# A change to a kernel

A Trainium2 kernel in Tile. Each change is traced through the code before it is run; then its result is given, and at the end why.

## The inputs

From the reference program:

~~~python
D_MODEL = 1024
BATCH = 1
SEQ = 512
DEPTH = 2
HEAD_DIM = 64
A_WIDTH = D_MODEL // 2
A_HEADS = A_WIDTH // HEAD_DIM
CHUNK = 128
B_WIDTH = D_MODEL // 2
CONV_WIDTH = 31
IN_WIDTH = 2 * A_WIDTH + 2 * B_WIDTH
ATTN_HEADS = D_MODEL // HEAD_DIM
DILATED_PATTERNS = ((128, 1), (512, 4), (2048, 16))
BLOCK = 128
ROPE_THETA = 10000.0
D_FF = 2816
FFN_CONV_WIDTH = 3
EPS = 1e-6
NEG = -1e30
NSA_Q_HEADS = 6
NSA_KV_HEADS = 2
NSA_HPG = NSA_Q_HEADS // NSA_KV_HEADS
NSA_WIDTH = NSA_Q_HEADS * HEAD_DIM
N_BRANCH = 3
NSA_KV_COLS = N_BRANCH * 2 * NSA_KV_HEADS * HEAD_DIM
CMP_BLOCK = 32
CMP_STRIDE = 16
CMP_HIDDEN = 64
SEL_BLOCK = 64
SEL_TOP_N = 16
WINDOW = 512
FORCE_SCORE = 1.0e4
GLA_HEADS = 6
GLA_DK = 32
GLA_DV = 64
GLA_WIDTH = GLA_HEADS * GLA_DV
GLA_GATE_RANK = 16
GLA_GATE_NORM = 16.0
GLA_CHUNK = 64
POOL_WINDOWS = (2, 4, 8, 16)
POOL_GROUPS = 4
POOL_GROUP = 64
POOL_WIDTH = POOL_GROUPS * POOL_GROUP
MIX_WIDTH = NSA_WIDTH + GLA_WIDTH + POOL_WIDTH
D_FF_2 = 4 * D_MODEL
def setup_inputs(seed=0):
    out = dict(first_inputs(seed))
    for name, value in second_inputs(seed + 1).items():
        if name != "x":
            out[name + "_2"] = value
    return out
def setup_inputs(seed=0):
    import zlib
    import numpy as np
    out = dict(_drawn_inputs(seed))
    spreads = {}
    factors = {'even_norm_g': 2.928,
     'even_b_in': 2.966,
     'even_v_ln_g': 8.0,
     'even_v_ln_b': 8.0,
     'even_b_s': 5.792,
     'even_conv_ln_g': 4.707,
     'even_conv_ln_b': 5.315,
     'odd_norm_g': 8.0,
     'ffn_norm_g': 2.909,
     'ffn_conv_b': 2.888,
     'cmp_pos_2': 22.687,
     'gla_b_gate_2': 8.0,
     'gla_norm_g_2': 23.32,
     'pool_scale_2': 22.406,
     'cmp_w1_2': 2.687}
    for name, (base, spread) in spreads.items():
        noise = np.random.default_rng([zlib.crc32(name.encode()), seed]).standard_normal(out[name].shape)
        drawn = base * np.exp(spread * noise) if base else spread * noise
        out[name] = jnp.asarray(drawn.astype(out[name].dtype))
    for name, factor in factors.items():
        out[name] = (out[name] * factor).astype(out[name].dtype)
    return out
~~~

## The kernel

This version passes the check below. Parts that the changes do not touch are left out, as marked.

~~~python
from collections import deque
from contextlib import ExitStack
import numpy as np
import concourse.bass as bass
import concourse.tile as tile
from concourse import mybir
from concourse._compat import with_exitstack
F32 = mybir.dt.float32
F32R = mybir.dt.float32r
AF = mybir.ActivationFunctionType
OP = mybir.AluOpType
S = 512
D = 1024
NT = 4
FF = 2816
FG1 = [(0, 11), (11, 22)]
FG2 = [(0, 11), (11, 22), (22, 32)]
ALPHA = 4.0 ** 0.25
BIG = 1.0e30
DUMP = None
def _seq_down(n):
    s = [(m, k) for m in (0, 1) for k in range(n - 1)]
    s += [(0, n - 1), (1, n - 1)]
    return s + [(m, k) for m in range(2, 8) for k in range(n)]
def _seq_out(early, late):
    s = [(m, k) for m in range(4) for k in early]
    s += [(m, k) for m in range(4) for k in late]
    return s + [(m, k) for m in range(4, 8) for k in early + late]
SEQ_EOUT = _seq_out([0, 1, 2, 3], [4, 5, 6, 7])
SEQ_WO = _seq_out([0, 1, 2, 3, 4, 5], [6, 7])
SEQ_OUT2 = _seq_out([0, 1, 6, 7], [3, 4, 5, 2])
_NQ, _NKV, _GATE, _GQ, _GK, _GV, _GLR, _GOG, _PU = 0, 384, 1152, 1170, 1362, 1554, 1938, 1954, 2338
def _r(a, n):
    return list(range(a, a + n))
# ... lines 35 to 41 left out
T_CMPK, T_CMPV, T_SLCK, T_WINK, T_Q, T_GQA, T_GKA, T_GB, T_PU, T_OG = 0, 1, 2, 3, 4, 7, 8, 9, 10, 12
def _rope_order(base):
    o = []
    for h in range(2):
        b = base + 64 * h
        o += _r(b, 16) + _r(b + 32, 16) + _r(b + 16, 16) + _r(b + 48, 16)
    return o
def _pack(w, pieces, per):
    out = []
    for i in range(0, len(pieces), per):
        out.append(np.concatenate([w[k * 128:(k + 1) * 128][:, cols] for k, cols in pieces[i:i + per]], axis=1))
    width = max(b.shape[1] for b in out)
    res = np.zeros((len(out), 128, width), w.dtype)
    for i, b in enumerate(out):
        res[i, :, :b.shape[1]] = b
    return res
def _sel(c):
    return slice(c[0], c[-1] + 1) if c == list(range(c[0], c[-1] + 1)) else c
def _weights(inp):
    segs = []
    def add(name, w, pieces, per=8):
        pieces = [(k, _sel(c)) for k, c in pieces]
        w = np.asarray(w)
        width = w[:1][:, pieces[0][1]].shape[1]
        segs.append((name, _pack(w, pieces, per), width, per, len(pieces)))
    def cols(m):
        return _r(m * 128, 128)
# ... lines 69 to 74 left out
    def ffn(l):
        up, dn = inp["ffn_w_up"][l], inp["ffn_w_down"][l]
        for g, (a, b) in enumerate(FG1):
            add(f"up{l}{g}", up, [(k, _r(FF * s + 128 * j, 128)) for j in range(a, b) for s in range(2) for k in K8])
            add(f"dn{l}{g}", dn, [(a + k, cols(m)) for m, k in _seq_down(b - a)])
# ... lines 80 to 100 left out
    def add(name, a):
        nonlocal n
        a = np.ascontiguousarray(a, dtype=np.float32)
        where[name] = n
        parts.append(a)
        n += a.shape[1]
    def cm(v):
        return np.asarray(v).reshape(-1, 128).T
    def pad(a):
        z = np.zeros((128, a.shape[1]), np.float32)
        z[:a.shape[0]] = a
        return z
# ... lines 113 to 122 left out
    for l in range(2):
        add(f"fw{l}", np.asarray(inp["ffn_conv_w"][l]).T.reshape(44, 128, 3).transpose(1, 0, 2).reshape(128, 132))
        add(f"fb{l}", cm(inp["ffn_conv_b"][l]))
        bg = np.asarray(inp["gla_b_gate_2"][l])
        add(f"bgA{l}", bg[:128, None])
        add(f"bgB{l}", np.concatenate([bg[128:], bg[128:]])[:, None])
        add(f"gg{l}", cm(inp["gla_norm_g_2"][l]))
        add(f"ps{l}", cm(inp["pool_scale_2"][l]))
        for nm in ("ln1_g", "ln1_b", "ln2_g", "ln2_b"):
            add(f"{nm}{l}", cm(inp[nm + "_2"][l]))
    add("eps6", np.full((128, 1), 1e-6))
    add("eps5", np.full((128, 1), 1e-5))
    sg = np.full((128, 1), 1.0 / 16.0)
    sg[64:] = -1.0 / 16.0
    add("sgn", sg)
    iw = np.zeros((128, 2))
    iw[:64, 0], iw[64:, 0], iw[:64, 1], iw[64:, 1] = 1 / 2, 1 / 4, 1 / 8, 1 / 16
    add("iw", iw)
    t = np.arange(16)
    ic = np.zeros((128, 2, 16))
    for g, wd in enumerate((2, 4, 8, 16)):
        ic[64 * (g % 2):64 * (g % 2) + 64, g // 2] = 1.0 / np.minimum(t + 1, wd)
    add("ic", ic.reshape(128, 32))
    return np.concatenate(parts, axis=1), where
def _rope_tab(theta_inv, rows_x1, rows_x2):
    ang = (np.arange(S, dtype=np.float32)[:, None] * theta_inv[None, :]).astype(np.float32)
    cos, sin = np.cos(ang).astype(np.float32), np.sin(ang).astype(np.float32)
    c, s = np.ones((128, S), np.float32), np.zeros((128, S), np.float32)
    for h in range(2):
        for i in range(len(theta_inv)):
            a, b = 64 * h + rows_x1[i], 64 * h + rows_x2[i]
            c[a], c[b] = cos[:, i], cos[:, i]
            s[a], s[b] = sin[:, i], -sin[:, i]
    return np.stack([c, s])
def _tables():
    half = np.arange(32, dtype=np.float32)
    inv1 = np.float32(10000.0) ** (-half / np.float32(32))
    r1 = [(i if i < 16 else 16 + i) for i in range(32)]
    r2 = [r + 16 for r in r1]
    rope1 = _rope_tab(inv1.astype(np.float32), r1, r2)
    h8 = np.arange(8, dtype=np.float32)
    inv2 = np.float32(500000.0) ** (-h8 * np.float32(2.0) / np.float32(16))
    rope2 = _rope_tab(inv2.astype(np.float32), list(range(8)), list(range(8, 16)))
    i = np.arange(128)[:, None]
    j = np.arange(128)[None, :]
    def lnc(d):
        dist = d * 128 + i - j
        c = ((dist >= 0) & (dist <= 128)).astype(int) + ((dist >= 0) & (dist % 4 == 0)) + ((dist >= 0) & (dist % 16 == 0))
        return np.where(c > 0, 8.0 * np.log(np.maximum(c, 1)), -BIG)
    m1 = np.concatenate([lnc(2), lnc(2), lnc(1), lnc(0)], axis=1)
    tri = np.where(j <= i, 0.0, -BIG)
    m2 = np.concatenate([np.zeros((128, 384)), tri], axis=1)
    tok = np.arange(S).reshape(4, 128)
    n = np.arange(31)
    mc = np.where((16 * n + 31)[None, None, :] <= tok[:, :, None], 0.0, -BIG)
    mcmp = np.full((128, 4, 32), -BIG)
    mcmp[:, :, :31] = mc.transpose(1, 0, 2)
    misc = np.concatenate([
        np.eye(128), np.ones((128, 128)), np.kron(np.eye(2), np.ones((64, 64))),
        mcmp.reshape(128, 128),
        (j >= i).astype(np.float64),
        np.tile((np.arange(64)[None, :] >= np.arange(64)[:, None]).astype(np.float64), (2, 1)),
    ], axis=1)
    sc = np.ones((128, S))
    sc[:, ::64] = 0.0
    tabs = np.stack([rope1[0], rope1[1], rope2[0], rope2[1], m1, m2, sc]).astype(np.float32)
    return tabs, misc.astype(np.float32)
def pack(inp):
    inp = {k: np.asarray(v) for k, v in inp.items()}
    arrays = {}
    segs = _weights(inp)
    for name, a, *_ in segs:
        arrays["w_" + name] = a
    arrays["xT"] = np.ascontiguousarray(inp["x"][0].T.reshape(8, 128, S))
    cols, where = _columns(inp)
    arrays["cols"] = cols
    arrays["tabs"], arrays["misc"] = _tables()
    arrays["wsT"] = inp["even_w_s"][0].transpose(2, 0, 1).reshape(128, 1024)
    rows = np.stack([inp["even_b_in"][0][512:1024], inp["even_v_ln_g"][0], inp["even_v_ln_b"][0]])
    arrays["vrows"] = rows
    arrays["b_s"] = inp["even_b_s"][0]
    arrays["cw1"] = inp["cmp_w1_2"].reshape(2, 2, 16, 128, 64).transpose(0, 1, 3, 2, 4).reshape(2, 2, 128, 1024)
    arrays["cw2"] = inp["cmp_w2_2"]
    arrays["cpos"] = inp["cmp_pos_2"].reshape(2, 2, 16, 128).transpose(0, 1, 3, 2)
    g2 = inp["gla_w_gate2_2"]
    arrays["wg2"] = np.concatenate([g2, g2[:, :, 128:]], axis=2)
    arrays["pw"] = inp["pool_w_2"]
    plan = [(name, width, per, n) for name, _, width, per, n in segs]
    return {k: np.ascontiguousarray(v) for k, v in arrays.items()}, plan, where
@with_exitstack
def tile_kernel(ctx, tc, aps, out, plan, where, dump=None):
    nc = tc.nc
    V, A, G, T = nc.vector, nc.scalar, nc.gpsimd, nc.tensor
    ctx.enter_context(tc.manual_schedule())
    res = ctx.enter_context(tc.tile_pool(name="res", bufs=1))
    pp = ctx.enter_context(tc.tile_pool(name="pp", bufs=1, space=bass.MemoryType.PSUM))
    def f(ap):
        return ap.bitcast(F32)
    def page(name, n=512, dt=F32):
        return res.tile([128, n], dt, name=name)
    NSTG, NHI, LD, LS = 4, 3, 4, 1
    stg = [page(f"stg{i}", 1024) for i in range(NSTG)]
    wlo = [page(f"wlo{i}", 1024, F32R) for i in range(NHI)]
    whi = [page(f"whi{i}", 1024, F32R) for i in range(NHI)]
    X = [page(f"x{i}") for i in range(8)]
    XH, XL, MH, ML = {}, {}, {}, {}
    cst = res.tile([128, aps["cols"].shape[1]], F32, name="cst")
    misc = res.tile([128, aps["misc"].shape[1]], F32, name="misc")
    rope_c, rope_s, mask = page("rope_c"), page("rope_s"), page("mask")
    rstd, sqacc = page("rstd"), page("sqacc")
    small = page("small", 64)
    NSCR = 54
    scr = deque(range(NSCR))
    slot, names = {}, [0]
    def new_page(dt):
        i = scr.popleft()
        names[0] += 1
        p = res.tile([128, 512], dt, name=f"pg{names[0]}", tag=f"pg{i}")
        slot[id(p)] = (i, p)
        return p
    banks = deque(pp.tile([128, 512], F32, name=f"bank{i}") for i in range(8))
    ident = misc[:, 0:128]
    ones = misc[:, 128:256]
    bones = misc[:, 256:384]
    mcmp = misc[:, 384:512].rearrange("p (i n) -> p i n", i=4)
    tri_st = misc[:, 512:640]
    tri64 = misc[:, 640:704]
    def col(name, i=0):
        return cst[:, where[name] + i:where[name] + i + 1]
    done = set()
    fast, slow, wait = [], [], deque()
    MAXSLOW = [2]
    def spawn(g):
        fast.append(g)
    def queue(g):
        wait.append(g)
    def step(lst):
        for g in list(lst):
            try:
                next(g)
            except StopIteration:
                lst.remove(g)
    def pump():
        step(fast)
        while wait and len(slow) < MAXSLOW[0]:
            slow.append(wait.popleft())
        step(slow)
    def drain():
        n = 0
        while fast or slow or wait:
            pump()
            n += 1
            assert n < 100000, "stuck"
    def until(*flags):
        while not all(f in done for f in flags):
            yield
    def need(flag):
        n = 0
        while flag not in done:
            pump()
            n += 1
            assert n < 100000, f"stuck on {flag}"
    def take(n, dt=F32):
        while len(scr) < n:
            yield
        return [new_page(dt) for _ in range(n)]
    def grab(n, dt=F32):
        k = 0
        while len(scr) < n:
            pump()
            k += 1
            assert k < 100000, "no page"
        return [new_page(dt) for _ in range(n)]
    def give(*ps):
        for p in ps:
            scr.append(slot.pop(id(p))[0])
    held = {"dense": 0, "task": 0}
    owner = {}
    NDENSE, NTASK = 5, 4
    def hold(who):
        b = banks.popleft()
        held[who] += 1
        owner[id(b)] = who
        return b
    def bank_task():
        while not banks or held["task"] >= NTASK:
            yield
        return hold("task")
    def bank_now():
        k = 0
        while not banks or held["dense"] >= NDENSE:
            pump()
            k += 1
            assert k < 100000, "no bank"
        return hold("dense")
    def free_bank(b):
        held[owner[id(b)]] -= 1
        banks.append(b)
    def drop(*dicts):
        for d in dicts:
            give(*d.values())
            d.clear()
    blocks, first_piece = [], []
    pieces = []
    for name, width, per, n in plan:
        nb = -(-n // per)
        for b in range(nb):
            cnt = min(per, n - b * per)
            for i in range(cnt):
                pieces.append((len(blocks), i * width, width))
            blocks.append((name, b, cnt * width))
    wpos = {"dma": 0, "split": 0, "piece": 0, "block": -1}
    def load(i):
        nm, b, w = blocks[i]
        nc.sync.dma_start(stg[i % NSTG][:, :w], aps["w_" + nm][b][:, :w])
        wpos["dma"] = i + 1
    def w_next():
        bi, off, width = pieces[wpos["piece"]]
        wpos["piece"] += 1
        if bi != wpos["block"]:
            wpos["block"] = bi
            while wpos["split"] <= min(bi + LS, len(blocks) - 1):
                i = wpos["split"]
                if wpos["dma"] <= i:
                    load(i)
                w = blocks[i][2]
                s, h = stg[i % NSTG][:, :w], whi[i % NHI][:, :w]
                A.copy(h, s)
                V.tensor_tensor(wlo[i % NHI][:, :w], s, f(h), OP.subtract)
                wpos["split"] += 1
            while wpos["dma"] <= min(bi + LD, len(blocks) - 1):
                load(wpos["dma"])
        return whi[bi % NHI][:, off:off + width], wlo[bi % NHI][:, off:off + width]
    def mm3(o, lh, ll, rh, rl, start, stop):
        T.matmul(o, lh, rh, start=start, stop=False, skip_group_check=True)
        T.matmul(o, lh, rl, start=False, stop=False, skip_group_check=True)
        T.matmul(o, ll, rh, start=False, stop=stop, skip_group_check=True)
# ... lines 360 to 376 left out
    def dense_n(width, flag, on_done):
        bk = [bank_now() for _ in range(NT)]
        for k in range(8):
            need(flag(k))
            wh, wl = w_next()
            for t in range(NT):
                sl = slice(t * 128, (t + 1) * 128)
                mm3(bk[t][:, :width], XH[k][:, sl], XL[k][:, sl], wh, wl, k == 0, k == 7)
            pump()
        for t in range(NT):
            on_done(t, bk[t])
    def split(h, l, src):
        A.copy(h, src)
        V.tensor_tensor(l, src, f(h), OP.subtract)
    def rms_part(tag, m, g):
        XH[m], XL[m] = yield from take(2, F32R)
        A.activation(XH[m], X[m], AF.Identity, scale=g)
        dst = sqacc if m == 0 else (yield from take(1))[0]
        A.activation(dst, X[m], AF.Square)
        yield
        V.scalar_tensor_tensor(XL[m], X[m], g, f(XH[m]), OP.mult, OP.subtract)
        if m:
            G.tensor_tensor(sqacc, sqacc, dst, OP.add)
            give(dst)
        done.add((tag, m))
    def rms_rstd(tag, nat=False):
        yield from until(*[(tag, m) for m in range(8)])
        yield
        yield
# ... lines 406 to 425 left out
        def ev(m, b):
            def go():
                V.tensor_tensor(X[m], X[m], b, OP.add)
                free_bank(b)
                if last:
                    yield from rms_part(tag, m, col(gname, m))
                return
                yield
            spawn(go())
# ... lines 435 to 463 left out
    def dbg(name, tiles):
        if dump and name in dump:
            drain()
            for i, t in enumerate(tiles):
                nc.sync.dma_start(aps["dbg_" + name][i], t)
    def even():
# ... lines 470 to 473 left out
        with tc.tile_pool(name="even", bufs=1) as ep:
            ws = ep.tile([128, 1024], F32, name="ws")
            nc.gpsimd.dma_start(ws, aps["wsT"])
            vrow = ep.tile([128, 1536], F32, name="vrow")
            nc.gpsimd.dma_start(vrow, aps["vrows"].rearrange("a n -> (a n)").partition_broadcast(128))
            bs = ep.tile([128, 4, 128], F32, name="bs")
            for h in range(8):
                nc.gpsimd.dma_start(bs[64 * (h % 2):64 * (h % 2) + 64, h // 2, :], aps["b_s"][h].partition_broadcast(64))
            hp = [ep.tile([128, 544], F32, name=f"hp{j}") for j in range(4)]
# ... lines 483 to 486 left out
            C, U, VN, E = {}, {}, {}, {}
            def zb_done(m, b):
                j, s = divmod(m, 2)
                def go():
                    yield from until((tag, "rstd"))
                    p, = yield from take(1)
                    V.tensor_tensor(p, b, rstd, OP.mult)
                    free_bank(b)
                    E[m] = p
                    yield
                    if s == 1:
                        A.activation(p, p, AF.Sigmoid, bias=col("b_in", 12 + j))
                        yield
                        V.scalar_tensor_tensor(hp[j][:, 32:544], E[m - 1], col("b_in", 8 + j), p, OP.add, OP.mult)
                        give(E[m - 1], p)
                        queue(conv(j))
                spawn(go())
            def conv(j):
                c, = yield from take(1)
                C[j] = c
                w0 = where["cw"] + 31 * j
                V.tensor_scalar(c, hp[j][:, 2:514], cst[:, w0:w0 + 1], col("cb", j), OP.mult, OP.add)
                for tap in range(1, 31):
                    V.scalar_tensor_tensor(c, hp[j][:, 2 + tap:514 + tap], cst[:, w0 + tap:w0 + tap + 1], c, OP.mult, OP.add)
                    if tap % 2 == 0:
                        yield
                done.add(("conv", j))
            def conv_out():
                yield from until(*[("conv", j) for j in range(4)])
                rs, = yield from take(1)
                yield from ln_stats([C[j] for j in range(4)], 4, 512, "eps6", rs)
                for j in range(4):
                    V.tensor_tensor(C[j], C[j], rs, OP.mult)
                    A.activation(C[j], C[j], AF.Silu, scale=col("clg", j), bias=col("clb", j))
                    yield
                    MH[4 + j], ML[4 + j] = yield from take(2, F32R)
                    split(MH[4 + j], ML[4 + j], C[j])
                    give(C[j])
                    done.add(("mix", 4 + j))
                    yield
                give(rs)
            def v_done(t, b):
                def go():
                    yield from until((tag, "rstd"))
                    p, = yield from take(1)
                    VN[t] = p
                    V.scalar_tensor_tensor(p, b, small[:, 2 * t:2 * t + 1], vrow[:, 0:512], OP.mult, OP.add)
                    free_bank(b)
                    A.activation(p, p, AF.Gelu_apprx_tanh)
                    yield
                    st = small[:, 8 + 8 * t:16 + 8 * t]
                    V.bn_stats(st[:, 0:6], p)
                    V.bn_aggr(st[:, 6:8], st[:, 0:6])
                    A.activation(st[:, 0:1], st[:, 7:8], AF.Sqrt, bias=col("eps6"))
                    yield
                    V.reciprocal(st[:, 0:1], st[:, 0:1])
                    V.tensor_scalar(p, p, st[:, 6:7], st[:, 0:1], OP.subtract, OP.mult)
                    V.tensor_tensor(p, p, vrow[:, 512:1024], OP.mult)
                    V.tensor_tensor(p, p, vrow[:, 1024:1536], OP.add)
                    done.add(("v", t))
                spawn(go())
            def u_done(j, b):
                def go():
                    p, = yield from take(1)
                    V.tensor_tensor(p, b, rstd, OP.mult)
                    free_bank(b)
                    A.activation(p, p, AF.Gelu_apprx_tanh, bias=col("b_in", j))
                    yield
                    yield from until(*[("v", t) for t in range(NT)])
                    mb = yield from bank_task()
                    for c in range(NT):
                        for e in range(2):
                            h = 2 * j + e
                            T.matmul(mb[64 * e:64 * e + 64, c * 128:(c + 1) * 128], VN[c][:, h * 64:h * 64 + 64],
                                     ws[:, h * 128:(h + 1) * 128], start=True, stop=True, skip_group_check=True)
                    yield
                    q, = yield from take(1)
                    q3 = q.rearrange("p (c t) -> p c t", c=4)
                    V.tensor_tensor(q3, mb.rearrange("p (c t) -> p c t", c=4),
                                    bs[:, j, None, :].to_broadcast([128, 4, 128]), OP.add)
                    free_bank(mb)
                    V.tensor_tensor(q, q, p, OP.mult)
                    yield
                    MH[j], ML[j] = yield from take(2, F32R)
                    split(MH[j], ML[j], q)
                    give(p, q)
                    done.add(("mix", j))
                spawn(go())
            xf = lambda k: (tag, k)
            dense_t([(m, k) for m in range(8) for k in range(8)], XH, XL, xf, zb_done)
            queue(conv_out())
            dense_n(512, xf, v_done)
            dense_t([(m, k) for m in range(4) for k in range(8)], XH, XL, xf, u_done)
            drop(XH, XL)
            dense_t(SEQ_EOUT, MH, ML, lambda k: ("mix", k), residual("f0", "ffn_g0"))
            drain()
            drop(VN, MH, ML)
        for k in range(8):
            done.discard(("mix", k))
    def ffn(l, nxt, gname, nat):
        tag = f"f{l}"
        with tc.tile_pool(name=f"ffn{l}", bufs=1) as fp:
            NU = 4
            up = [fp.tile([128, 516], F32, name=f"up{i}") for i in range(NU)]
            for t in up:
                G.memset(t[:, 0:4], 0.0)
            ctr = [0]
            for gi, (a, b_) in enumerate(FG1):
                E = {}
                def up_done(m, b, a=a, E=E, gi=gi):
                    j, s = divmod(m, 2)
                    ch = (a + j) + 22 * s
                    w0 = where[f"fw{l}"] + 3 * ch
                    def go():
                        yield from until((tag, "rstd"))
                        u = up[ctr[0] % NU]
                        ctr[0] += 1
                        V.tensor_tensor(u[:, 4:516], b, rstd, OP.mult)
                        free_bank(b)
                        c, = yield from take(1)
                        A.activation(c, u[:, 4:516], AF.Identity, scale=cst[:, w0 + 2:w0 + 3], bias=col(f"fb{l}", ch))
                        yield
                        V.scalar_tensor_tensor(c, u[:, 3:515], cst[:, w0 + 1:w0 + 2], c, OP.mult, OP.add)
                        V.scalar_tensor_tensor(c, u[:, 2:514], cst[:, w0:w0 + 1], c, OP.mult, OP.add)
                        if s == 0:
                            A.activation(c, c, AF.Silu)
                            E[j] = c
                            done.add((tag, gi, "g", j))
                        else:
                            yield from until((tag, gi, "g", j))
                            V.tensor_tensor(c, c, E[j], OP.mult)
                            yield
                            MH[j], ML[j] = yield from take(2, F32R)
                            split(MH[j], ML[j], c)
                            give(c, E[j])
                            done.add((tag, gi, j))
                    spawn(go())
                n = b_ - a
                dense_t([(m, k) for m in range(2 * n) for k in range(8)], XH, XL, lambda k: (tag, k), up_done)
                if gi == len(FG1) - 1:
                    drop(XH, XL)
                dense_t(_seq_down(n), MH, ML, lambda k, gi=gi: (tag, gi, k),
                        residual(nxt, gname, gi == len(FG1) - 1, nat))
                drop(MH, ML)
            drain()
    def attention(q, k, vsel, scale, gate, O, o_ap):
        pg = (yield from take(3)) + (yield from take(6, F32R))
        P = [pg[1][:, 384:512], pg[2][:, 0:256], pg[1][:, 0:384], pg[0]]
        st = pg[2][:, 256:272]
        for i in (3, 2, 1, 0):
            w = (i + 1) * 128
            b = yield from bank_task()
            T.matmul(b[:, :w], q[:, i * 128:(i + 1) * 128], k[:, :w], start=True, stop=True)
            yield
            V.tensor_tensor_reduce(P[i], b[:, :w], mask[:, 512 - w:], 1.0, -3.0e38, OP.add, OP.max, st[:, i:i + 1])
            free_bank(b)
            V.tensor_scalar(st[:, 4 + i:5 + i], st[:, i:i + 1], -scale, None, OP.mult)
            A.activation(P[i], P[i], AF.Exp, bias=st[:, 4 + i:5 + i], scale=scale, accum_out=st[:, 8 + i:9 + i])
        yield
        V.reciprocal(st[:, 12:16], st[:, 8:12])
        if gate is not None:
            V.tensor_tensor(st[:, 12:16], st[:, 12:16], gate, OP.mult)
        for i in (3, 2, 1, 0):
            V.tensor_scalar(P[i], P[i], st[:, 12 + i:13 + i], None, OP.mult)
        yield
        PT = {}
        for gi, grp in enumerate(((0,), (1, 3), (2,))):
            b = yield from bank_task()
            c = 0
            hi, lo = pg[3 + gi], pg[6 + gi]
            for j in grp:
                PT[j] = (hi[:, c:c + 512 - 128 * j], lo[:, c:c + 512 - 128 * j])
                for i in range(j, 4):
                    T.transpose(b[:, c:c + 128], P[i][:, j * 128:(j + 1) * 128], ident)
                    c += 128
            yield
            A.copy(hi[:, :c], b[:, :c])
            V.tensor_tensor(lo[:, :c], b[:, :c], f(hi[:, :c]), OP.subtract)
            free_bank(b)
        yield
        if O["bank"] is None:
            O["bank"] = yield from bank_task()
        ob = o_ap(O["bank"])
        for j in range(4):
            vh, vl = vsel(j)
            ph, pl = PT[j]
            o = ob[:, j * 128:512]
            T.matmul(o, vh, ph, start=O["n"] == 0, stop=False, skip_group_check=True)
            T.matmul(o, vh, pl, start=False, stop=False, skip_group_check=True)
            O["n"] += 1
            T.matmul(o, vl, ph, start=False, stop=O["left"] == 1 and j == 3, skip_group_check=True)
        O["left"] -= 1
        give(*pg)
    def rope(b, cosx, sinx, shuf, dst, tmp):
        V.tensor_tensor(tmp, b, sinx, OP.mult)
        V.tensor_tensor(dst, b, cosx, OP.mult)
        V.stream_shuffle(tmp, tmp, shuf)
        V.tensor_tensor(dst, dst, tmp, OP.add)
    def odd():
        tag = "o"
        nc.gpsimd.dma_start(rope_c, aps["tabs"][0])
        nc.gpsimd.dma_start(rope_s, aps["tabs"][1])
        nc.gpsimd.dma_start(mask, aps["tabs"][4])
        shuf = _r(16, 16) + _r(0, 16)
        QK = {}
        def tabs():
            yield from until((tag, "rstd"))
            V.tensor_tensor(rope_c, rope_c, rstd, OP.mult)
            V.tensor_tensor(rope_s, rope_s, rstd, OP.mult)
            done.add((tag, "tabs"))
        spawn(tabs())
        VHd, VLd = {}, {}
        VH = lambda t, g: VHd[t, g]
        VL = lambda t, g: VLd[t, g]
        heads = [0]
        def v_done(g):
            def cb(t, b):
                def go():
                    yield from until((tag, "rstd"))
                    sc = small[:, 2 * t:2 * t + 1]
                    VHd[t, g], VLd[t, g] = yield from take(2, F32R)
                    A.activation(VH(t, g), b, AF.Copy, scale=sc)
                    yield
                    V.scalar_tensor_tensor(VL(t, g), b, sc, f(VH(t, g)), OP.mult, OP.subtract)
                    free_bank(b)
                    done.add(("vo", t, g))
                spawn(go())
            return cb
        def head(p, e, O):
# ... lines 716 to 718 left out
            rows = slice(64 * e, 64 * e + 64)
            yield from until(*[("vo", t, g) for t in range(4)])
            yield from attention(q[rows], k[rows],
                                 lambda j: (VH(j, g)[:, c * 64:c * 64 + 64], VL(j, g)[:, c * 64:c * 64 + 64]),
# ... lines 723 to 735 left out
        def qk_done(m, b):
            p, s = divmod(m, 2)
            def go():
                yield from until((tag, "tabs"))
                while heads[0] > 3:
                    yield
                d, t = yield from take(2)
                rope(b, rope_c, rope_s, shuf, d, t)
                free_bank(b)
                give(t)
                if s == 0:
                    QK[p] = [d]
                else:
                    QK[p].append(d)
                    heads[0] += 2
                    queue(head(p, 0, dict(bank=None, n=0, left=1)))
                    queue(head(p, 1, dict(bank=None, n=0, left=1)))
# ... lines 753 to 762 left out
    def layer2(l, lp):
        tag = f"h{l}"
        cw1 = lp.tile([128, 2, 1024], F32, name="cw1")
        cw2 = lp.tile([64, 128], F32, name="cw2")
        cpos = lp.tile([128, 32], F32, name="cpos")
        wg2 = lp.tile([16, 256], F32, name="wg2")
        pw = lp.tile([128, 256], F32, name="pw")
# ... lines 770 to 783 left out
        nat = lp.tile([128, 4, 48], F32, name="nat")
        kend = lp.tile([128, 4, 192], F32, name="kend")
        kct = lp.tile([128, 64], F32, name="kct")
        vcb = lp.tile([64, 128], F32, name="vcb")
        V.memset(vcb, 0.0)
        shuf = _r(8, 8) + _r(0, 8) + _r(16, 16)
        VH, VL, GV = grab(4, F32R), grab(4, F32R), grab(4)
# ... lines 791 to 795 left out
        MIXH, MIXL = MH, ML
        def na_done(t, b):
            def go():
                for br in range(2):
                    src = b[:, 128 * br:128 * br + 128].rearrange("p (g c) -> p g c", g=2)
                    dh = VH[t][:, 192 * br:192 * br + 256].rearrange("p (g c) -> p g c", g=2)[:, :, 0:64]
                    dl = VL[t][:, 192 * br:192 * br + 256].rearrange("p (g c) -> p g c", g=2)[:, :, 0:64]
                    A.copy(dh, src)
                    V.tensor_tensor(dl, src, f(dh), OP.subtract)
                A.copy(nat[:, t, 18:34], b[:, 274:290])
                A.activation(nat[:, t, 0:18], b[:, 256:274], AF.Sigmoid)
                free_bank(b)
                done.add((tag, "na", t))
                return
                yield
            spawn(go())
        def nb_done(t, b):
            def go():
                A.copy(GV[t][:, 0:384], b[:, 0:384])
                free_bank(b)
                done.add((tag, "gv", t))
                return
                yield
            spawn(go())
        GL = {}
        def gla_gates():
            yield from until(*[(tag, "na", t) for t in range(4)])
            b = yield from bank_task()
            for t in range(4):
# ... lines 825 to 857 left out
        QS = 32.0 ** -0.5
        def gla_in(m, b):
            def go():
                yield from until((tag, "gates"))
                if m == T_GQA:
                    GL["qA"], = yield from take(1)
                    V.scalar_tensor_tensor(GL["qA"], b, QS, GL["eA"], OP.mult, OP.mult)
                    free_bank(b)
                elif m == T_GKA:
                    V.tensor_tensor(GL["iA"], b, GL["iA"], OP.mult)
                    V.tensor_tensor(GL["kA"], b, GL["kA"], OP.mult)
                    free_bank(b)
                else:
                    GL["qB"], GL["iB"] = yield from take(2)
                    V.scalar_tensor_tensor(GL["qB"][0:64], b[0:64], QS, GL["eB"][0:64], OP.mult, OP.mult)
                    V.tensor_tensor(GL["iB"][0:64], b[64:128], GL["eB"][64:128], OP.mult)
                    V.tensor_tensor(GL["kB"][64:128], b[64:128], GL["kB"][64:128], OP.mult)
                    free_bank(b)
                    queue(gla_main())
                done.add((tag, "gla", m))
            spawn(go())
        def gla_main():
            yield from until(*[(tag, "gla", m) for m in (T_GQA, T_GKA, T_GB)])
            yield from until(*[(tag, "gv", t) for t in range(4)])
            for t in range(4):
                b = yield from bank_task()
                T.transpose(b[:, 0:128], GL["kA"][:, 128 * t:128 * t + 128], ident)
                T.transpose(b[:, 128:192], GL["kB"][64:128, 128 * t:128 * t + 128], ident[64:128, 64:128])
                yield
                A.copy(kend[:, t, :], b[:, 0:192])
                free_bank(b)
            give(GL["kA"], GL["kB"])
            sA, sB = yield from take(2)
            for c in range(8):
                if c < 7:
                    t, hf = divmod(c, 2)
                    rows = slice(64 * hf, 64 * hf + 64)
                    b = yield from bank_task()
                    T.matmul(b[:, 0:256], kend[rows, t, 0:128], GV[t][rows, 0:256], start=True, stop=True, skip_group_check=True)
                    T.matmul(b[0:64, 256:384], kend[rows, t, 128:192], GV[t][rows, 256:384], start=True, stop=True,
                             skip_group_check=True)
                    yield
                    for h in range(6):
                        s, e, hr = (sA, GL["eA"], slice(32 * h, 32 * h + 32)) if h < 4 else (
                            sB, GL["eB"], slice(32 * (h - 4), 32 * (h - 4) + 32))
                        dst = s[hr, 64 * (c + 1):64 * (c + 1) + 64]
                        src = b[hr, 64 * h:64 * h + 64]
                        if c == 0:
                            V.tensor_copy(dst, src)
                        else:
                            V.scalar_tensor_tensor(dst, s[hr, 64 * c:64 * c + 64], e[hr, 64 * c + 63:64 * c + 64], src,
                                                   OP.mult, OP.add)
                    free_bank(b)
                    yield
            at = yield from take(4)
            for h in range(6):
                q, kk, hr = (GL["qA"], GL["iA"], slice(32 * h, 32 * h + 32)) if h < 4 else (
                    GL["qB"], GL["iB"], slice(32 * (h - 4), 32 * (h - 4) + 32))
                b = yield from bank_task()
                for c in range(8):
                    t, hf = divmod(c, 2)
                    ck = slice(64 * c, 64 * c + 64)
                    T.matmul(b[64 * hf:64 * hf + 64, 64 * t:64 * t + 64], kk[hr, ck], q[hr, ck],
                             start=True, stop=True, skip_group_check=True, tile_position=(hr.start, 64 * hf))
                yield
                V.tensor_tensor(at[h // 2][:, 256 * (h % 2):256 * (h % 2) + 256].rearrange("p (t c) -> p t c", t=4),
                                b[:, 0:256].rearrange("p (t c) -> p t c", t=4),
                                tri64[:, None, :].to_broadcast([128, 4, 64]), OP.mult)
                free_bank(b)
            for p in range(3):
                o, sq = yield from take(2)
                for hf in range(2):
                    rows = slice(64 * hf, 64 * hf + 64)
                    ob = yield from bank_task()
                    for e in range(2):
                        h = 2 * p + e
                        q, s, hr = (GL["qA"], sA, slice(32 * h, 32 * h + 32)) if h < 4 else (
                            GL["qB"], sB, slice(32 * (h - 4), 32 * (h - 4) + 32))
                        for t in range(4):
                            c = 2 * t + hf
                            oc = ob[64 * e:64 * e + 64, 64 * t:64 * t + 64]
                            T.matmul(oc, GV[t][rows, 64 * h:64 * h + 64], at[p][rows, 256 * e + 64 * t:256 * e + 64 * t + 64],
                                     start=True, stop=c == 0, skip_group_check=True, tile_position=(64 * hf, 64 * e))
                            if c:
                                T.matmul(oc, s[hr, 64 * c:64 * c + 64], q[hr, 64 * c:64 * c + 64], start=False, stop=True,
                                         skip_group_check=True, tile_position=(hr.start, 64 * e))
                    yield
                    half = lambda x: x.rearrange("p (t hf c) -> p hf t c", t=4, hf=2)[:, hf]
                    A.activation(half(sq), ob[:, 0:256].rearrange("p (t c) -> p t c", t=4), AF.Square)
                    V.tensor_copy(half(o), ob[:, 0:256].rearrange("p (t c) -> p t c", t=4))
                    free_bank(ob)
                b = yield from bank_task()
                T.matmul(b, bones, sq, start=True, stop=True)
                yield
                A.activation(sq, b, AF.Sqrt, scale=1.0 / 64.0, bias=col("eps6"))
                free_bank(b)
                V.reciprocal(sq, sq)
                V.tensor_tensor(o, o, sq, OP.mult)
                give(sq)
                yield from until((tag, "og", p))
                V.scalar_tensor_tensor(o, o, col(f"gg{l}", p), GL["og", p], OP.mult, OP.mult)
                yield
                MIXH[3 + p], MIXL[3 + p] = yield from take(2, F32R)
                split(MIXH[3 + p], MIXL[3 + p], o)
                give(o, GL["og", p])
                done.add(mixf(3 + p))
            give(sA, sB, *at)
            give(GL["qA"], GL["qB"], GL["iA"], GL["iB"], GL["eA"], GL["eB"])
        def og_in(p, b):
            def go():
                GL["og", p], = yield from take(1)
                A.activation(GL["og", p], b, AF.Silu)
                free_bank(b)
                done.add((tag, "og", p))
                return
                yield
            spawn(go())
        def pu_in(i, b):
            def go():
                u, s, s2 = [lp.tile([128, 528], F32, name=f"pl{i}{n}", tag=f"pl{n}") for n in range(3)]
                for z in (u, s, s2):
                    G.memset(z[:, 0:16], 0.0)
                A.copy(u[:, 16:528], b)
                free_bank(b)
                yield
                hl = slice(64, 128)
                p, = yield from take(1)
                V.tensor_tensor(s[:, 16:528], u[:, 16:528], u[:, 15:527], OP.add)
                if i == 0:
                    V.tensor_tensor(s2[hl, 16:528], s[hl, 16:528], s[hl, 14:526], OP.add)
                    V.tensor_copy(s2[0:64, 16:528], s[0:64, 16:528])
                    w = s2
                else:
                    V.tensor_tensor(s2[:, 16:528], s[:, 16:528], s[:, 14:526], OP.add)
                    yield
                    V.tensor_tensor(s[:, 16:528], s2[:, 16:528], s2[:, 12:524], OP.add)
                    V.tensor_tensor(s2[hl, 16:528], s[hl, 16:528], s[hl, 8:520], OP.add)
                    V.tensor_copy(s2[0:64, 16:528], s[0:64, 16:528])
                    w = s2
                V.scalar_tensor_tensor(p, w[:, 16:528], col("iw", i), u[:, 16:528], OP.mult, OP.subtract)
                ic = cst[:, where["ic"] + 16 * i:where["ic"] + 16 * i + 16]
                V.tensor_tensor(p[:, 0:16], w[:, 16:32], ic, OP.mult)
                V.tensor_tensor(p[:, 0:16], p[:, 0:16], u[:, 16:32], OP.subtract)
                yield
                bb = yield from bank_task()
                T.matmul(bb, pw[:, 128 * i:128 * i + 128], p, start=True, stop=True)
                yield
                A.activation(p, bb, AF.Copy, scale=col(f"ps{l}", i))
                free_bank(bb)
                yield
                MIXH[6 + i], MIXL[6 + i] = yield from take(2, F32R)
                split(MIXH[6 + i], MIXL[6 + i], p)
                give(p)
                done.add(mixf(6 + i))
            spawn(go())
        NS = {}
        def compress(s, t2):
            g16 = yield from take(2)
            gt = [p.rearrange("p (r g n) -> p r g n", r=8, g=2) for p in g16]
            for g in range(2):
                for hf in range(2):
                    src = t2[g][:, 16 * hf:16 * hf + 496].rearrange("p (n r two) -> p r n two", n=31, two=2)[:, :, :, 0]
                    V.tensor_tensor(gt[hf][:, :, g, 0:31], src,
                                    cpos[:, 16 * s + 8 * hf:16 * s + 8 * hf + 8].unsqueeze(2).to_broadcast([128, 8, 31]), OP.add)
            give(*t2)
            yield
            b = yield from bank_task()
            for rr in range(16):
                T.matmul(b[0:64, 0:62].rearrange("p (g n) -> p g n", g=2), cw1[:, s, 64 * rr:64 * rr + 64],
                         gt[rr // 8][:, rr % 8, :, 0:31], start=rr == 0, stop=rr == 15)
                if rr % 4 == 3:
                    yield
            hid = g16[0]
            A.activation(hid[0:64, 0:62], b[0:64, 0:62], AF.Gelu_apprx_tanh)
            free_bank(b)
            yield
            b = yield from bank_task()
            if s == 0:
                T.matmul(b[0:64, 0:62], cw2[:, 0:64], hid[0:64, 0:62], start=True, stop=True)
                yield
                A.copy(kct[0:64, 0:31], b[0:64, 0:31])
                A.copy(kct[64:128, 0:31], b[0:64, 31:62])
            else:
                for g in range(2):
                    T.matmul(b[0:31, 64 * g:64 * g + 64], hid[0:64, 31 * g:31 * g + 31], cw2[:, 64:128], start=True, stop=True,
                             skip_group_check=True)
                yield
                for g in range(2):
                    A.copy(vcb[32 * g:32 * g + 31, 64 * g:64 * g + 64], b[0:31, 64 * g:64 * g + 64])
            free_bank(b)
            give(*g16)
            done.add((tag, "cmp", s))
        def kv_in(m, b):
            def go():
                if m == T_CMPV:
                    src = b
                else:
                    d, t = yield from take(2)
                    rope(b, rope_c, rope_s, shuf, d, t)
                    free_bank(b)
                    give(t)
                    src = d
                yield
                if m in (T_CMPK, T_CMPV):
                    t2 = yield from take(2)
                    for g in range(2):
                        A.copy(t2[g][0:64, :], src[64 * g:64 * g + 64, :])
                        A.copy(t2[g][64:128, 0:511], src[64 * g:64 * g + 64, 1:512])
                        V.memset(t2[g][64:128, 511:512], 0.0)
                    if m == T_CMPV:
                        free_bank(b)
                    else:
                        give(src)
                    queue(compress(0 if m == T_CMPK else 1, t2))
                else:
                    NS[m] = src
                    if m >= T_Q:
                        queue(nsa(m - T_Q))
            spawn(go())
        def nsa(t):
            q = NS[T_Q + t]
            O = dict(bank=None, n=0, left=5)
            gates = lambda g, br: nat[:, :, (g * 9 + t * 3 + br)]
            yield from until((tag, "cmp", 0), (tag, "cmp", 1))
            bg = [(yield from bank_task()), (yield from bank_task())]
            b4 = [b[:, 0:128].rearrange("p (i n) -> p i n", i=4) for b in bg]
            for g in range(2):
                rows = slice(64 * g, 64 * g + 64)
                for i in range(4):
                    T.matmul(b4[g][:, i, 0:31], q[rows, 128 * i:128 * i + 128], kct[rows, 0:31], start=True, stop=True,
                             skip_group_check=True)
            pc, pt = yield from take(2)
            yield
            p3 = pc[:, 0:256].rearrange("p (i g n) -> p i g n", i=4, g=2)
            for g in range(2):
                V.tensor_tensor(p3[:, :, g, 0:31], b4[g][:, :, 0:31], mcmp[:, :, 0:31], OP.add)
                free_bank(bg[g])
            V.memset(p3[:, :, :, 31:32], -BIG)
            f3 = pc[:, 0:256].rearrange("p (x n) -> p x n", x=8)
            mx, tm, sm = pc[:, 256:264], pc[:, 264:272], pc[:, 272:280]
            V.tensor_reduce(mx, f3, mybir.AxisListType.X, OP.max)
            V.tensor_scalar(tm, mx, -0.1 * BIG, None, OP.is_gt)
            V.tensor_tensor(mx, mx, tm, OP.mult)
            V.tensor_tensor(f3, f3, mx.unsqueeze(2).to_broadcast([128, 8, 32]), OP.subtract)
# ... lines 1102 to 1123 left out
            def head(g, br):
                kk = NS[(T_SLCK, T_WINK)[br]]
                rows = slice(64 * g, 64 * g + 64)
                base = 192 * br + 64 * g
                yield from until(*[(tag, "na", tt) for tt in range(4)])
                yield from attention(q[rows], kk[rows], lambda j: (VH[j][:, base:base + 128], VL[j][:, base:base + 128]),
                                     0.125, gates(g, 1 + br), O, lambda bk: bk)
# ... lines 1131 to 1143 left out
        def t_done(m, b):
            if m in (T_GQA, T_GKA, T_GB):
                gla_in(m, b)
            elif m in (T_PU, T_PU + 1):
                pu_in(m - T_PU, b)
            elif m >= T_OG:
                og_in(m - T_OG, b)
            else:
                kv_in(m, b)
# ... lines 1153 to 1158 left out
        LN = ln_block(f"m{l}", f"ln1_g{l}", f"ln1_b{l}")
# ... lines 1160 to 1178 left out
        def ev(m, b):
            def go():
                V.scalar_tensor_tensor(X[m], X[m], ALPHA, b, OP.mult, OP.add)
                free_bank(b)
                cnt[0] += 1
                if cnt[0] == 8:
                    spawn(fin())
                return
                yield
            spawn(go())
# ... lines 1189 to 1193 left out
                def go():
                    c, = yield from take(1)
                    A.activation(c, b, AF.Relu)
                    free_bank(b)
                    yield
                    V.tensor_tensor(c, c, c, OP.mult)
                    yield
                    MH[j], ML[j] = yield from take(2, F32R)
                    split(MH[j], ML[j], c)
                    give(c)
                    done.add((tag, gi, j))
                spawn(go())
            def part(m, b, first=gi == 0):
                def go():
                    if first:
                        V.scalar_tensor_tensor(X[m], X[m], ALPHA, b, OP.mult, OP.add)
                    else:
                        V.tensor_tensor(X[m], X[m], b, OP.add)
                    free_bank(b)
                    return
                    yield
                spawn(go())
            cnt = [0]
            def last(m, b, cnt=cnt):
                def go():
                    V.tensor_tensor(X[m], X[m], b, OP.add)
                    free_bank(b)
                    cnt[0] += 1
                    if cnt[0] == 8:
                        spawn(fin())
                    return
                    yield
                spawn(go())
# ... lines 1227 to 1246 left out
    def final_norm():
        for m in range(8):
            V.tensor_tensor(X[m], X[m], rstd, OP.mult)
            V.tensor_scalar(X[m], X[m], col("fin_g", m), None, OP.mult)
            XH[m], XL[m] = grab(2, F32R)
            split(XH[m], XL[m], X[m])
            done.add(("h0", m))
# ... lines 1254 to 1265 left out
    for l in range(2):
        with tc.tile_pool(name=f"l2{l}", bufs=1) as lp:
# ... lines 1268 to 1271 left out
def kernel(**inputs):
# ... lines 1273 to 1280 left out
    for name, a in packed.items():
        arrays[f"in_{name}_dram"] = a
        aps[name] = nc.dram_tensor(f"in_{name}_dram", a.shape, _mybir.dt.from_np(a.dtype), kind="ExternalInput").ap()
    out = nc.dram_tensor("out_0_dram", (8, 128, S), _mybir.dt.from_np(_np.dtype("float32")), kind="ExternalOutput").ap()
# ... lines 1285 to 1290 left out
~~~

## The check

Each version is built for the chip and then run in the instruction-level simulator with its race detector on. The run must end, and the outputs must be finite and agree with the reference within bounds. A version can fail by a data race, a semaphore race, a deadlock, NaN or inf, wrong values, a read of memory that it has not written, or a refusal by the build. The simulator fills memory that was never written with NaN and refuses most reads of bytes that still belong to an earlier tile. Tile gives a tile its slot at its first write; tiles of one tag take their slots in the order in which the code first writes them, while other ready work may be reordered; a deadlock over slots is found when the kernel is built. The race detector takes semaphore waits and drains, with what follows from them, as order. Queue order serves between TensorE's matmuls and transposes, except in the row-tile case below; on another engine it does not order a compute instruction's write after an earlier compute instruction's read, whatever the distance. It also counts as data races, when nothing orders them, two engines on one PSUM bank and 32-partition quadrant, reads included; two matmuls from different row tiles of one tiling mode into one bank and quadrant; and two Pool instructions in which different Q7 cores both read or both write the same 16 partitions, the cores being counted from each operand's start partition. A wait on an engine's compute instruction covers its earlier compute instructions. Most reads of SBUF or PSUM bytes last written under another tensor's name are refused, padding included.

## Change 1, to the kernel above

~~~diff
--- before.py
+++ after.py
@@ -220,7 +220,7 @@
         return ap.bitcast(F32)
     def page(name, n=512, dt=F32):
         return res.tile([128, n], dt, name=name)
-    NSTG, NHI, LD, LS = 4, 3, 4, 1
+    NSTG, NHI, LD, LS = 4, 4, 5, 2
     stg = [page(f"stg{i}", 1024) for i in range(NSTG)]
     wlo = [page(f"wlo{i}", 1024, F32R) for i in range(NHI)]
     whi = [page(f"whi{i}", 1024, F32R) for i in range(NHI)]
@@ -231,7 +231,7 @@
     rope_c, rope_s, mask = page("rope_c"), page("rope_s"), page("mask")
     rstd, sqacc = page("rstd"), page("sqacc")
     small = page("small", 64)
-    NSCR = 54
+    NSCR = 50
     scr = deque(range(NSCR))
     slot, names = {}, [0]
     def new_page(dt):
@@ -603,12 +603,14 @@
                         ctr[0] += 1
                         V.tensor_tensor(u[:, 4:516], b, rstd, OP.mult)
                         free_bank(b)
+                        yield
                         c, = yield from take(1)
                         A.activation(c, u[:, 4:516], AF.Identity, scale=cst[:, w0 + 2:w0 + 3], bias=col(f"fb{l}", ch))
                         yield
                         V.scalar_tensor_tensor(c, u[:, 3:515], cst[:, w0 + 1:w0 + 2], c, OP.mult, OP.add)
                         V.scalar_tensor_tensor(c, u[:, 2:514], cst[:, w0:w0 + 1], c, OP.mult, OP.add)
                         if s == 0:
+                            yield
                             A.activation(c, c, AF.Silu)
                             E[j] = c
                             done.add((tag, gi, "g", j))
@@ -974,6 +976,8 @@
             spawn(go())
         def pu_in(i, b):
             def go():
+                if i:
+                    yield from until((tag, "pu", i - 1))
                 u, s, s2 = [lp.tile([128, 528], F32, name=f"pl{i}{n}", tag=f"pl{n}") for n in range(3)]
                 for z in (u, s, s2):
                     G.memset(z[:, 0:16], 0.0)
@@ -998,6 +1002,7 @@
                 ic = cst[:, where["ic"] + 16 * i:where["ic"] + 16 * i + 16]
                 V.tensor_tensor(p[:, 0:16], w[:, 16:32], ic, OP.mult)
                 V.tensor_tensor(p[:, 0:16], p[:, 0:16], u[:, 16:32], OP.subtract)
+                done.add((tag, "pu", i))
                 yield
                 bb = yield from bank_task()
                 T.matmul(bb, pw[:, 128 * i:128 * i + 128], p, start=True, stop=True)
~~~

### Trace

1. Hunks in order.
 - `NHI` 3→4, `LD` 4→5, `LS` 1→2, with `NSTG` still 4: touches `stg`, `whi`, `wlo`.
 - `NSCR` 54→50: four fewer `pg` tags.
 - `up_done`: a `yield` after `free_bank(b)`, and a `yield` before the Silu. Touches `up[...]`, `c`, `E`.
 - `pu_in`: a wait on `(tag, "pu", i - 1)`, and a `done.add` after the last use of `u`. Touches tags `pl0`..`pl2`.

2. Space. `wlo` and `whi` gain one 1024-column fp32 page each: 2 × 4096 = 8192 B per partition. Four pages of 512 columns leave: 4 × 2048 = 8192 B. The `res` total is unchanged.

3. Does `LD` = 5 overwrite a staging buffer that is still to be split, with only four?
 - Block 0: the split loop runs i = 0, 1, 2, each loaded first by `if wpos["dma"] <= i`. Loads 3, 4, 5 follow. Load 4 goes to `stg[0]` and load 5 to `stg[1]`, both traced after splits 0 and 1.
 - Block 7: split 9 reads `stg[1]`, then load 12 goes to `stg[0]`, whose block 8 was split a block earlier.
 - Last block: both bounds clamp to `len(blocks) - 1`, so nothing loads.
 - In general load bi+5 lands on the slot of bi+1, which is at most `split - 2`. Tile orders the DMA after those reads. A preload in an omitted line cannot be judged; the `if` shows that the loop does not need one.

4. Are `whi`/`wlo` overwritten under a live block? At block bi the split writes slot (bi+2)%4, last holding bi−2. Its matmuls were traced before the first piece of bi. At block 7, slot 1 held block 5, while 6, 7 and 8 sit in slots 2, 3 and 0. The old distance was also bi−2 (bi+1 modulo 3). Returned slices belong to bi only, so the write waits for matmuls already issued, and no cycle forms.

5. The `up` ring, `NU` = 4. A buffer is written at pump t, read by the Identity at t+1 and by the two `scalar_tensor_tensor` at t+2; formerly the last read came at t+1. Could a fourth-later callback write it in between?
 - One up tile has 8 k pieces. `dense_t` is omitted, but `dense_n` pumps once per k; at that rate callbacks lie about 8 pumps apart and four of them about 32.
 - Tasks piling up before `(tag, "rstd")` are the sharp case: five resumed in one pump would overwrite slot 0. The printed part of `rms_rstd` shows only two yields after its flags.
 - A blocked `take(1)` would stretch the life. Group 1 holds 16 `XH`/`XL` and at most 22 `MH`/`ML` pages: 38, leaving 12 of 50. It should not block for long.

6. The Silu yield. `E[j]` and the flag `(tag, gi, "g", j)` are both set after it, and the s = 1 task does `yield from until((tag, gi, "g", j))` before reading `E[j]`. `c` belongs to its own task, and the ACT read of VectorE's result is a traced dependency. Closed.

7. `pu_in`. Task 0 skips the wait. Task 1 holds its dense bank until task 0 reaches `done.add((tag, "pu", i))`, after the last `V.tensor_tensor(p[:, 0:16], p[:, 0:16], u[:, 16:32], OP.subtract)`. From there task 0 touches only `p`, so the bufs-1 tags are rewritten after all earlier accesses in trace order. `tag` carries l, so layer 1 cannot meet layer 0's flag. Task 0 needs one page and no further bank before its flag, so the wait can end.

8. Can 50 pages starve a task, ending in an assertion such as "no page" or "stuck"?
 - layer2 during projection: 16 `XH`/`XL`, 12 `VH`/`VL`/`GV`, 8 `GL`, 5 `NS` and 3 `og` make 44. Pool outputs add 4, for 48. `gla_main` gives `kA`, `kB` before `sA`, `sB`, net zero. A `pc`, `pt` pair reaches 50. With every `og` in, projection can finish; if `XH`/`XL` are dropped there, 16 pages return.
 - A bad order remains imaginable: `at` (4), `o`, `sq` and `pc`, `pt` taken before the `og` pages.
 - odd: 16 `XH`/`XL`, up to 16 V pages, some `MH`/`ML` and `QK`, then 9 for an attention. With 8 such extras this is 49. It is tight, and the `QK` releases in `head` and the V releases are omitted.
 - The deciding releases and orders are not printed, so no starvation is established.

9. Weighing. Staging and split rings, space and the pool handoff all close on printed lines. The riskiest new access is load bi+5 into the slot of bi+1, closed by `while wpos["split"] <= min(bi + LS, len(blocks) - 1)` running before the load loop. The remaining doubt is page starvation at 50, which would surface as a stuck schedule at build; behind it comes the longer life of `up`. The forecast is a pass.

Verdict before the run: it passes the check (chance of passing: 69 in 100).

### Result

The version passed the check.

## Why change 1 passed

A near version deadlocked:

~~~text
DeadlockException: Deadlock detected!
Tile pl10_8873 (needed by I-8876, InstMemset from kernel.py::979) is waiting for a slot of tag 'pl0' of pool 'l20' (bufs=1); all of that tag's slots are held by pl00_8804.
If the tiles on a line above must be live at the same time, raise bufs= for their tag or give some of them another tag.
  line 1285, in kernel: with _tile.TileContext(nc) as tc:
~~~

From that version to this one:

~~~diff
--- before.py
+++ after.py
@@ -604,4 +604,5 @@
                         V.tensor_tensor(u[:, 4:516], b, rstd, OP.mult)
                         free_bank(b)
+                        yield
                         c, = yield from take(1)
                         A.activation(c, u[:, 4:516], AF.Identity, scale=cst[:, w0 + 2:w0 + 3], bias=col(f"fb{l}", ch))
@@ -610,4 +611,5 @@
                         V.scalar_tensor_tensor(c, u[:, 2:514], cst[:, w0:w0 + 1], c, OP.mult, OP.add)
                         if s == 0:
+                            yield
                             A.activation(c, c, AF.Silu)
                             E[j] = c
@@ -975,4 +977,6 @@
         def pu_in(i, b):
             def go():
+                if i:
+                    yield from until((tag, "pu", i - 1))
                 u, s, s2 = [lp.tile([128, 528], F32, name=f"pl{i}{n}", tag=f"pl{n}") for n in range(3)]
                 for z in (u, s, s2):
@@ -999,4 +1003,5 @@
                 V.tensor_tensor(p[:, 0:16], w[:, 16:32], ic, OP.mult)
                 V.tensor_tensor(p[:, 0:16], p[:, 0:16], u[:, 16:32], OP.subtract)
+                done.add((tag, "pu", i))
                 yield
                 bb = yield from bank_task()
~~~

The easiest place to break is the handoff of tags `pl0` to `pl2`, which layer2's `pu_in` tasks share in a pool with `bufs=1`. Task 0 copies the bank into `u`, yields, and needs `p, = yield from take(1)` before it writes its remaining reads of `u`. If task 1 starts in that gap, its `G.memset(z[:, 0:16], 0.0)` stands in the code before task 0's last reads. It then waits for a slot that those later reads must release.

The near version's message shows this: `pl10_8873`, needed by I-8876, an InstMemset, waits while `pl00_8804` holds `pl0` of pool `l20`. Here `yield from until((tag, "pu", i - 1))` delays task 1 until `done.add((tag, "pu", i))`, traced after the last use of `u`, `s` and `s2`.

The deciding rule, in part from the Tile behaviour that the check states and from the message, is that a tag's tiles get slots at first write, in code order, and keep them until their last access, and that under `tc.manual_schedule()` a first write waiting for its slot holds up everything written after it on its engine. The original kernel had only its pacing and 54 pages as protection. With 50 pages a delay at `take(1)` is the likely trigger; the pump count was not run. The two yields in `up_done` lie in another function and do not order these tiles.

On a chip. No chip run of this version is shown, and a pass in the simulator leaves that open.

The trace in hindsight. The forecast was right. Step 7 decided it: it names the flag, the last read of `u` and the `bufs=1` tags. Step 9 is false in "The riskiest new access is load bi+5 into the slot of bi+1": the near version has the same staging lines and failed at `pl0`, so the handoff of step 7 was the riskiest place. The other numbers recount: 8192 B both ways in step 2, loads 3, 4, 5 and slot 1 in steps 3 and 4, and 38, 44, 48, 50 and 49 in steps 5 and 8. Step 5's pacing and its gathering before `rstd` rest on omitted lines and a guess; step 8 rests on omitted releases. The pass settles the starvation doubt of step 8 and the `up` ring doubt for this build only.

To carry over. When a change cuts a page pool in a kernel of interleaved generator tasks, check every task that can block between writing a `bufs=1` tile and its last read, and find the line that stops the next task of that tag from writing first.
